# A change to a kernel

A Trainium2 kernel in raw Bass. Each change is traced through the code before it is run; then its result is given, and at the end why.

## The inputs

From the reference program:

~~~python
D_MODEL = 1024
BATCH = 1
SEQ = 512
DEPTH = 2
GRID_W = 64
CTX_LEN = 256
ROPE_BASE = 10000.0
Q_BLOCK = 128
EPS = 1e-6
MLA_HEADS = D_MODEL // 128
MLA_NOPE = 64
MLA_ROPE = 32
MLA_QK = MLA_NOPE + MLA_ROPE
MLA_V = 64
Q_LORA = 3 * D_MODEL // 8
KV_LORA = D_MODEL // 4
MLA_IN = Q_LORA + KV_LORA + MLA_ROPE
CONV_CH = D_MODEL // 2
CONV_K = 31
EVEN_IN = MLA_IN + 2 * CONV_CH
EVEN_OUT = MLA_HEADS * MLA_V + CONV_CH
RW_N = 64
RW_HEADS = D_MODEL // 128
RW_DIM = RW_HEADS * RW_N
DECAY_LORA = 64
ICLR_LORA = 64
GATE_LORA = 128
SHIFT_K = 3
RW_IN = 3 * RW_DIM + 2 * DECAY_LORA + 2 * ICLR_LORA + GATE_LORA
GN_EPS = 64e-5
NA_HEADS = D_MODEL // 128
NA_DIM = 64
WIN_H = 8
WIN_W = 16
NA_IN = 3 * NA_HEADS * NA_DIM
ODD_IN = RW_IN + NA_IN
ODD_OUT = RW_DIM + NA_HEADS * NA_DIM
N_EXPERTS = 16
D_EXPERT = D_MODEL
EC_FACTOR = 2
N_HEADS = 16
HEAD_DIM = D_MODEL // N_HEADS
HD = N_HEADS * HEAD_DIM
ROT_DIM = HEAD_DIM // 4
ROPE_THETA = 500000.0
N_KV_GROUPS = 2
CMP_LEN = 32
def setup_inputs(seed=0):
    out = dict(first_inputs(seed))
    for name, value in second_inputs(seed + 1).items():
        if name != "x":
            out[name + "_2"] = value
    return out
def setup_inputs(seed=0):
    import zlib
    import numpy as np
    out = dict(_drawn_inputs(seed))
    spreads = {}
    factors = {'norm1_g': 3.21,
     'mla_q_norm': 8.0,
     'mla_kv_norm': 7.194,
     'mla_q_g': 8.0,
     'mla_k_g': 8.0,
     'cv_dw_b': 5.405,
     'cv_ln_g': 4.174,
     'cv_ln_b': 8.0,
     'rw_w2': 4.635,
     'rw_k_k': 4.117,
     'rw_k_a': 3.308,
     'rw_r_k': 2.944,
     'rw_gn_g': 5.622,
     'rw_gn_b': 8.0,
     'na_q_g': 8.0,
     'na_k_g': 8.0,
     'na_rpb': 6.93,
     'a_norm_2': 4.938,
     'a_b_f_2': 2.942,
     'a_q_gain_2': 8.0,
     'a_k_gain_2': 7.623,
     'kv_norm_2': 8.0,
     'kc_pe_2': 8.0,
     'vc_pe_2': 63.198,
     'kc_gain_2': 8.0,
     'ks_gain_2': 8.0,
     'kw_gain_2': 8.0,
     'b_norm_2': 8.0,
     'b_b_gate_2': 49.39,
     'b_q_gain_2': 8.0,
     'f_norm_2': 2.744,
     'f_conv_b_2': 5.716}
    for name, (base, spread) in spreads.items():
        noise = np.random.default_rng([zlib.crc32(name.encode()), seed]).standard_normal(out[name].shape)
        drawn = base * np.exp(spread * noise) if base else spread * noise
        out[name] = __import__('jax').numpy.asarray(drawn.astype(out[name].dtype))
    for name, factor in factors.items():
        out[name] = (out[name] * factor).astype(out[name].dtype)
    return out
~~~

## The kernel

This version passes the check below. Parts that the changes do not touch are left out, as marked.

~~~python
from contextlib import ExitStack
import concourse.bass as bass
import numpy as np
from concourse import mybir
F32 = mybir.dt.float32
F32R = mybir.dt.float32r
I32 = mybir.dt.int32
ALU = mybir.AluOpType
ACT = mybir.ActivationFunctionType
AX_X = mybir.AxisListType.X
P = 128
D = 1024
KD = D // P
SEQ = 512
CTX = 256
LT = SEQ // P
CT = CTX // P
NT = LT + CT
TOK = SEQ + CTX
EPS = 1e-6
# ... lines 21 to 24 left out
    turn = 0
    LOW, HALF = 100, 70
    def __init__(self, nc):
        self.nc = nc
    def __enter__(self):
        self.ctx = ExitStack()
# ... lines 31 to 34 left out
    def sb(self, name, shape, dt=F32):
        return self.ctx.enter_context(self.nc.sbuf_tensor(f"{name}_{Stage.turn}", shape, dt))
    def ps(self, name, shape, dt=F32):
        return self.ctx.enter_context(self.nc.psum_tensor(f"{name}_{Stage.turn}", shape, dt))
    def sem(self, name):
        s = self.nc.alloc_semaphore(f"{name}_{Stage.turn}", num=self.next)
        self.next += 1
        self.sems.append(s)
        return s
    def block(self):
        self.ctx.enter_context(ExitStack())
        return self.ctx.enter_context(self.nc.Block(no_gpsimd_drain=True))
# ... lines 47 to 51 left out
    def __init__(self, eng, sem):
        self.eng, self.sem, self.n = eng, sem, 0
# ... lines 54 to 70 left out
def modulation(nc, cT, ada_w, ada_b, modT, gates, mod_dram, ident, first=(), rest=()):
    W, HK, NL, NP = 512, KD // 2, 4, 3
# ... lines 73 to 80 left out
        land = st.sb("ada_landing", [P, NL, HK, W])
        wh, wl = (st.sb(f"ada_{n}", [P, NP, HK, W], F32R) for n in ("hi", "lo"))
        mod = st.sb("mod", [2, 6 * D])
        bias = st.sb("ada_bias", [2, 6 * D])
# ... lines 85 to 185 left out
def norm_turn(nc, x, width, outT, segments, ident, keep=None, lowT=None):
    K = width // P
    tiles = [t for s in segments for t in range(s[0], s[0] + s[1])]
    n = len(tiles)
    t0 = tiles[0]
    with Stage(nc) as st:
        junk = st.sb("squares", [P, width])
        xn = keep if keep is not None else st.sb("normed", [P, n, width])
        ss = st.sb("sum_squares", [P, n])
        rms = st.sb("mean_square", [P, n])
        rt = st.sb("root", [P, n])
        rs = st.sb("inverse_root", [P, n])
        ps = [st.ps(f"turn_ps{i}", [P, 512]) for i in range(4)]
        squared = st.sem("squared")
        mean_ready = st.sem("mean_ready")
        root_ready = st.sem("root_ready")
# ... lines 202 to 212 left out
        def _(act):
            for i, t in enumerate(tiles):
                if i:
                    act.wait_ge(squared, i)
                nc.scalar.activation(junk[:, :], x[:, t, 0:width], ACT.Square, accum_out=ss[:, i:i + 1]) \
                    .then_inc(squared, 1)
            act.wait_ge(mean_ready, 1)
            nc.scalar.activation(rt[:, :], rms[:, :], ACT.Sqrt).then_inc(root_ready, 1)
            if lowT is not None:
                u = 0
                for first, count, gain, shift in segments:
                    for k in range(K):
# ... lines 225 to 228 left out
                        else:
                            ins = nc.scalar.activation(to, src, ACT.Identity, scale=gain[:, k:k + 1],
                                                       bias=shift[:, k:k + 1])
# ... lines 232 to 234 left out
        def _(dve):
            dve.wait_ge(squared, n)
            nc.vector.tensor_scalar(rms[:, :], ss[:, :], 1.0 / width, EPS, ALU.mult, ALU.add).then_inc(mean_ready, 1)
            dve.wait_ge(root_ready, 1)
            nc.vector.reciprocal(rs[:, :], rt[:, :]).then_inc(inv_ready, 1)
# ... lines 240 to 268 left out
        def _(pool):
            for u, (first, count, gain, shift, k) in enumerate(units if shifted else ()):
                pool.wait_ge(kept, u + 1)
                nc.gpsimd.tensor_scalar(lowT[:, k, first * P:(first + count) * P], part[:, u % 4, 0:count * P],
                                        shift[:, k:k + 1], None, ALU.add).then_inc(low_ready, 1)
        @block.tensor
        def _(pe):
            u = 0
            for first, count, gain, shift in segments:
                pe.wait_ge(normed, first - t0 + count)
                for k in range(K):
                    if u >= 4:
                        pe.wait_ge(kept, u - 3)
                    for j in range(count):
                        mm = nc.tensor.transpose(ps[u % 4][:, j * P:(j + 1) * P],
# ... lines 284 to 290 stand in the diff
    pieces = [(job, a, min(a + PW, job[2])) for job in jobs for a in range(0, job[2], PW)]
    whole_tiles = sorted({t for job in jobs for t in job[3]}) if whole is not None else []
    def units(piece):
        job, a, b = piece
        if job[0] == "tok":
            return [(t,) for t in job[3]]
        return [(f, r) for f in range(a // P, b // P) for r in job[3]]
    before = [sum(len(units(p)) for p in pieces[:c]) for c in range(len(pieces) + 1)]
    with Stage(nc) as st:
        land = st.sb("w_landing", [P, RING, K, PW])
        wh, wl = (st.sb(f"w_{n}", [P, RING, K, PW], F32R) for n in ("hi", "lo"))
        ps = [st.ps(f"lin_ps{i}", [P, 512]) for i in range(NB)]
        landed = [st.sem(f"w_landed{i}") for i in range(RING)]
        low_landed = [st.sem(f"low_landed{k}") for k in range(K if low_from is not None else 0)]
        beside_done = st.sem("beside_done")
# ... lines 306 to 314 left out
        def _(sp):
            for c, (job, a, b) in enumerate(pieces):
                if c >= RING:
                    sp.wait_ge(split, c - RING + 1)
                sp.dma_start(land[:, c % RING, :, 0:b - a], wv[:, :, job[1] + a:job[1] + b]).then_inc(landed[c % RING], 16)
        @block.gpsimd
        def _(pool):
            for k in range(len(low_landed)):
                pool.dma_start(hl[:, k, :], low_from[:, k, :]).then_inc(low_landed[k], 16)
            for dst, src in beside:
                pool.dma_start(dst, src).then_inc(beside_done, 16)
            if beside:
                pool.wait_ge(beside_done, 16 * len(beside))
# ... lines 328 to 359 left out
        def _(act):
            def hi_part(c):
                if c < len(pieces):
                    _, a, b = pieces[c]
                    act.wait_ge(landed[c % RING], 16 * (c // RING + 1))
                    if c >= RING:
                        act.wait_ge(summed, before[c - RING + 1])
# ... lines 367 to 375 left out
        def _(dve):
            chain = Chain(dve, chained)
            def lo_part(c):
                if c < len(pieces):
                    _, a, b = pieces[c]
                    dve.wait_ge(hi_ready, c + 1)
                    nc.vector.tensor_tensor(wl[:, c % RING, :, 0:b - a], land[:, c % RING, :, 0:b - a],
                                            wh[:, c % RING, :, 0:b - a].bitcast(F32), ALU.subtract).then_inc(split, 1)
            lo_part(0)
            for i, t in enumerate(whole_tiles):
                cols = slice(t * P, (t + 1) * P)
                dve.wait_ge(rows_hi, i + 1)
                nc.vector.tensor_tensor(hl[:, :, cols], whole[:, :, cols], hh[:, :, cols].bitcast(F32), ALU.subtract) \
                    .then_inc(rows_split, 1)
            for c in range(1, RING):
                lo_part(c)
            u = 0
            for c, piece in enumerate(pieces):
                job, a, b = piece
                for unit in units(piece):
                    dve.wait_ge(summed, u + 1)
                    if job[0] == "tok":
                        ins = job[4](ps[u % NB][:, 0:b - a], chain, *unit, a, b)
                    else:
                        ins = job[4](ps[u % NB][:, 0:unit[1][1] - unit[1][0]], chain, *unit)
# ... lines 401 to 406 stand in the diff
    chunks = [(job, g) for job in jobs for g in range(2)]
    with Stage(nc) as st:
        land = st.sb("w_landing", [P, NL, HK, 512])
        wh, wl = (st.sb(f"w_{n}", [P, NP, HK, 512], F32R) for n in ("hi", "lo"))
        ps = [[st.ps(f"lin_ps{i}_{t}", [P, 512]) for t in range(B)] for i in range(2)]
        landed = [st.sem(f"w_landed{i}") for i in range(NL)]
# ... lines 413 to 419 left out
        rows = [sum(len(j[2]) for j in jobs[:n]) for n in range(len(jobs) + 1)]
        @block.sync
        def _(sp):
            for c, ((c0, width, _, _), g) in enumerate(chunks):
                if c >= NL:
                    sp.wait_ge(split, c - NL + 1)
                sp.dma_start(land[:, c % NL, :, 0:width], wv[g][:, :, c0:c0 + width]).then_inc(landed[c % NL], 16)
        @block.tensor
        def _(pe):
            for c, ((c0, width, tiles, _), g) in enumerate(chunks):
                n = c // 2
                pe.wait_ge(split, c + 1)
                if n >= 2 and g == 0:
                    pe.wait_ge(kept, rows[n - 1])
# ... lines 434 to 444 left out
        def _(act):
            for c, ((c0, width, _, _), g) in enumerate(chunks):
                act.wait_ge(landed[c % NL], 16 * (c // NL + 1))
# ... lines 448 to 452 left out
        def _(dve):
# ... lines 454 to 459 left out
            def keep_rows(n):
                c0, width, tiles, keep = jobs[n]
                for i, t in enumerate(tiles):
                    if i < len(tiles) - 1:
                        dve.wait_ge(summed, rows[n] - n + i + 1)
                    else:
                        dve.wait_ge(used, 2 * n + 2)
                    keep(ps[n % 2][i][:, 0:width], chain, t).then_inc(kept, 1)
# ... lines 468 to 473 left out
def head_norm(nc, z, tiles, heads, dim, gain, pre=None, rope=None, scale=1.0):
    n = len(tiles)
    with Stage(nc) as st:
        sq = st.sb("squares", [P, n, heads, dim])
        ss = st.sb("sum_squares", [P, n, heads])
        rt = st.sb("root", [P, n, heads])
        assembled = st.sem("assembled")
        squared = st.sem("squared")
        mean_ready = st.sem("mean_ready")
        root_ready = st.sem("root_ready")
# ... lines 484 to 495 left out
        def _(act):
            if pre:
                act.wait_ge(assembled, 1)
            for i, t in enumerate(tiles):
                nc.scalar.activation(sq[:, i], z[:, t], ACT.Square).then_inc(squared, 1)
            act.wait_ge(mean_ready, 1)
            nc.scalar.activation(rt[:, :, :], ss[:, :, :], ACT.Sqrt).then_inc(root_ready, 1)
        @block.vector
        def _(dve):
# ... lines 505 to 522 left out
            if rope:
                rtiles, c0, halves, w, cos, sin = rope
                W = halves * 2 * w
# ... lines 526 to 544 left out
def turn(nc, jobs, ident, split=False):
# ... lines 546 to 623 left out
def attention(nc, units, ident, scale, dv=64, beside=()):
# ... lines 625 to 638 left out
        scored = st.sem("scored")
# ... lines 640 to 752 left out
def glu_padded(nc, a, gate, hp, pad):
    with Stage(nc) as st:
# ... lines 755 to 758 left out
        def _(act):
            nc.scalar.activation(gate, gate, ACT.Sigmoid).then_inc(sig, 1)
# ... lines 761 to 768 left out
def depthwise_steps(nc, hp, w, bias, acc):
    CK, CC = w.shape[2], hp.shape[1]
# ... lines 771 to 784 left out
def layer_norm_rows(nc, x, tiles, width):
    n = len(tiles)
    with Stage(nc) as st:
        stats = st.sb("stats", [P, n, 6])
        mv = st.sb("mean_var", [P, n, 2])
        rt = st.sb("root", [P, n])
        var_ready = st.sem("var_ready")
        root_ready = st.sem("root_ready")
# ... lines 793 to 795 left out
        def _(act):
            act.wait_ge(var_ready, 1)
            nc.scalar.activation(rt[:, :], rt[:, :], ACT.Sqrt).then_inc(root_ready, 1)
        @block.vector
        def _(dve):
            chain = Chain(dve, chained)
            for i, t in enumerate(tiles):
                last = nc.vector.bn_stats(stats[:, i, :], x[:, t, 0:width])
            chain(last)
            for i in range(n):
                last = nc.vector.bn_aggr(mv[:, i, :], stats[:, i, :])
            chain(last)
            nc.vector.tensor_scalar(rt[:, :], mv[:, :, 1], EPS, None, ALU.add).then_inc(var_ready, 1)
            dve.wait_ge(root_ready, 1)
# ... lines 810 to 813 left out
def silu_turn(nc, x, tiles, width, outT, gain, bias, ident):
    K = width // P
    groups = [tiles[i:i + 4] for i in range(0, len(tiles), 4)]
    with Stage(nc) as st:
# ... lines 818 to 821 left out
        jobs = [(k, g) for g in groups for k in range(K)]
# ... lines 823 to 831 left out
        def _(act):
            for u, (k, g) in enumerate(jobs):
                act.wait_ge(turned, u + 1)
                nc.scalar.activation(outT[:, k, g[0] * P:(g[-1] + 1) * P], ps[u % 4][:, 0:len(g) * P], ACT.Silu,
                                     bias=bias[:, k:k + 1], scale=gain[:, k:k + 1]).then_inc(kept, 1)
N_EXP = 16
def expert_rows(nt):
    LR = 2 * SEQ // N_EXP
    CR = 2 * CTX // N_EXP if nt > LT else 0
    return LR, CR, [(0, LT, 0, LR)] + ([(LT, CT, LR, LR + CR)] if CR else [])
def modulated_gains(nc, g, modT, part, gm):
    def steps(chain):
# ... lines 844 to 850 stand in the diff
    R = LR + CR
    RT = R if CR else P
    rows_of = [0] * LT + [1] * (nt - LT)
    NROW = 2 if CR else 1
    E = N_EXP
    HK, QK, NL, NP = KD // 2, KD // 4, 4, 3
    order = [(w, 0, q) for w in (w1, w3) for q in range(4)]
    for e in range(1, E):
        order += [(w1, e, q) for q in range(4)] + [(w3, e, q) for q in range(4)] + [(w2, e - 1, q) for q in range(4)]
    order += [(w2, E - 1, q) for q in range(4)]
    G1, GE = 8, 12
# ... lines 862 to 879 stand in the diff
        left = st.sb("left", [E, nt * P])
        topv = st.sb("top_values", [E, R])
        top8 = st.sb("top_index", [E, R], mybir.dt.uint32)
# ... lines 883 to 885 left out
        nT = st.sb("normedT", [P, KD, nt * P])
        with nc.sbuf_tensor(f"normed_rows_{i}", [P, nt, D], F32) as h:
            pass
        wl = [st.sb(f"w_lo{c}", [P, QK, D], F32R) for c in range(NP)]
        p1 = st.ps("gate_ps", [P, D])
        p3 = st.ps("up_ps", [P, D])
        py = st.ps("down_ps", [P, D])
# ... lines 893 to 902 stand in the diff
        a_turned, top_ready, top_turned = st.sem("affinity_turned"), st.sem("top_ready"), st.sem("top_turned")
        idx_ready = st.sem("tokens_ready")
        chained = st.sem("chained")
# ... lines 906 to 924 left out
        def _(sp):
            def load(g):
                w, e, q = order[g]
                if g >= NL:
                    sp.wait_ge(split, g - NL + 1)
# ... lines 930 to 939 stand in the diff
            for t in range(nt):
                sp.wait_ge(h_ready, t + 1)
                sp.dma_start(tile_rows(t, h_dram), h[:, t, :]).then_inc(h_stored, 16)
            for row, (t0, n, r0, r1) in enumerate(seqs):
                sp.dma_start(g2r[r0:r1, :], mod_dram[row, 5 * D:6 * D].partition_broadcast(r1 - r0)) \
                    .then_inc(g2_landed, 16)
            for t in range(nt):
                sp.dma_start(tile_rows(t, sum_dram), x[:, t, :]).then_inc(x_stored, 16)
            for g in range(NL, len(order)):
                load(g)
            sp.wait_ge(y_added, 16 * E)
            for t in range(nt):
                sp.dma_start(x[:, t, :], tile_rows(t, sum_dram)).then_inc(x_back, 16)
            sp.wait_ge(x_back, 16 * nt)
        @block.gpsimd
        def _(pool):
# ... lines 956 to 960 left out
            pool.wait_ge(h_stored, 16 * nt)
            gather(0)
            gather(1)
            pool.wait_ge(x_stored, 16 * nt)
# ... lines 965 to 971 left out
                nc.gpsimd.indirect_dma_start(out=sum_dram,
                                             out_offset=bass.IndirectOffsetOnAxis(ap=idx[:, e:e + 1], axis=0),
                                             in_=ys[e % 2], in_offset=None, compute_op=ALU.add).then_inc(y_added, 16)
# ... lines 975 to 980 stand in the diff
                    pe.wait_ge(n_kept, 2 * (t - 1))
                for k in range(KD):
# ... lines 983 to 995 stand in the diff
            mm.then_inc(a_turned, 1)
            pe.wait_ge(top_ready, 1)
            nc.tensor.transpose(misc[1][0:R, 0:E], topv[:, :], ident[0:E, 0:E])
            nc.tensor.transpose(misc[1][0:R, E:2 * E], topi[:, :], ident[0:E, 0:E]).then_inc(top_turned, 1)
            def turn_rows(e):
                pe.wait_ge(gathered[e % 2], 16 * (e // 2 + 1))
                for half in range(2):
                    for kk in range(HK):
                        k = half * HK + kk
                        mm = nc.tensor.transpose(misc[half][:, kk * R:(kk + 1) * R], rows[e % 2][:, k * P:(k + 1) * P],
                                                 ident[0:R, 0:R])
                    mm.then_inc(rows_turned, 1)
            def quarter(out, v, g):
                pe.wait_ge(split, g + 1)
                q, c = order[g][2], g % NP
                for kk in range(QK):
                    k = q * QK + kk
                    first, last = k == 0, k == KD - 1
                    for n in range(2):
                        cols = slice(n * 512, (n + 1) * 512)
                        nc.tensor.matmul(out[0:R, cols], v[0][:, k, :], wh[c][:, kk, cols], start=first, stop=False,
                                         skip_group_check=True)
                        nc.tensor.matmul(out[0:R, cols], v[0][:, k, :], wl[c][:, kk, cols], start=False, stop=False,
                                         skip_group_check=True)
# ... lines 1020 to 1057 left out
        def _(act):
            def hi_part(g):
                if g >= len(order):
                    return
                act.wait_ge(landed[g % NL], 16 * (g // NL + 1))
                if g >= NP:
                    act.wait_ge(used, g - NP + 1)
                nc.scalar.activation(wh[g % NP][:, :, :], land[g % NL][:, :, :], ACT.Copy).then_inc(hi_ready, 1)
# ... lines 1066 to 1069 left out
                                         ps[half][:, 0:HK * width].rearrange("p (k r) -> p k r", k=HK)[:, :, 0:R],
                                         ACT.Copy).then_inc(done, 1)
            def silu(e):
                act.wait_ge(used, (4 if e == 0 else G1 + (e - 1) * GE + 4))
# ... lines 1074 to 1091 stand in the diff
                hi_part(g)
            turned_hi(misc, R, xs[0], 0, rows_turned, xs_hi)
            for g in range(NP, G1):
                hi_part(g)
# ... lines 1096 to 1113 left out
        def _(dve):
# ... lines 1115 to 1117 left out
            def lo_part(g):
# ... lines 1119 to 1121 left out
                tt(wl[g % NP][:, :, :], land[g % NL][:, :, :], wh[g % NP][:, :, :].bitcast(F32), ALU.subtract) \
# ... lines 1123 to 1129 left out
            def hidden(e, used_up):
                dve.wait_ge(silu_ready, e + 1)
                dve.wait_ge(used, used_up)
                tt(hid[0:R, :], p3[0:R, :], hid[0:R, :], ALU.mult).then_inc(hid_ready, 1)
            def rows_out(e, used_up):
                dve.wait_ge(used, used_up)
                if e >= 2:
# ... lines 1137 to 1154 stand in the diff
            dve.wait_ge(scored, 1)
            chain(nc.vector.tensor_reduce(m[:, :], pl, AX_X, ALU.max))
            tt(ex[:, :, :], pl, m[:, :].unsqueeze(2).broadcast_to(wide), ALU.subtract).then_inc(ready, 1)
            dve.wait_ge(expd, 1)
            chain(nc.vector.tensor_reduce(s[:, :], ex[:, :, :], AX_X, ALU.add))
            chain(nc.vector.reciprocal(s[:, :], s[:, :]))
# ... lines 1161 to 1177 left out
            dve.wait_ge(h_stored, 16 * nt)
# ... lines 1179 to 1188 left out
            for f in range(E - 1):
# ... lines 1190 to 1195 left out
                hidden(f + 1, g0 + 8)
# ... lines 1197 to 1202 left out
                rows_out(f, g0 + GE)
            turned_lo(misc, RT, hT[0], hT[1], E - 1, hid_hi, hid_kept)
            lo_part(G1 + GE * (E - 1) + 3)
# ... lines 1206 to 1212 stand in the diff
        def sb(name, shape, c=ctx):
            return c.enter_context(nc.sbuf_tensor(name, shape, F32))
        with nc.sbuf_tensor("h1T_low_0", [P, KD, TOK], F32R) as hl:
            pass
        catT = sb("mixedT", [P, KD, TOK])
        with ExitStack() as c1:
            gm = sb("gm1_0", [P, 2, KD], c1)
            U = sb("mla_in", [P, NT, QL + KVL + RD], c1)
            modulated_gains(nc, d["norm1_g"][:, 0, :], modT, 1, gm)
            tiles = list(range(NT))
            M = QL + KVL + RD
            with ExitStack() as c2:
                A = sb("conv_a", [P, 4, TOK], c2)
                G = sb("conv_gate", [P, 4, TOK], c2)
                with nc.sbuf_tensor("h1T_0", [P, KD, TOK], F32R) as hT:
# ... lines 1228 to 1234 left out
                           [("tok", 0, M, tiles, keepU),
                            ("feat", M, CONV, [(0, SEQ), (SEQ, TOK)], keepF(A)),
                            ("feat", M + CONV, CONV, [(0, SEQ), (SEQ, TOK)], keepF(G))])
# ... lines 1238 to 1241 left out
            V = sb("kv_0", [P, NT, H8, 128], c1)
            Z = sb("qk_0", [P, NT, H8, DQ], c1)
# ... lines 1244 to 1262 left out
            def assemble(chain):
                last = nc.vector.tensor_copy(Z[:, :, :, 0:64].rearrange("p t h d -> p (t h) d"),
                                             V[:, :, :, 0:64].rearrange("p t h d -> p (t h) d"))
                for t in tiles:
                    last = nc.vector.tensor_copy(Z[:, t, :, 64:DQ], U[:, t, QL + KVL:].unsqueeze(1)
# ... lines 1268 to 1273 left out
            for h in range(H8):
                for t in range(NT):
                    lo, hi = (0, NT) if t < LT else (LT, NT)
# ... lines 1277 to 1280 left out
                    units.append((mms, n, [V[:, j, h, 64:128] for j in range(lo, hi)], O[:, t, h * 64:(h + 1) * 64]))
            acc = U[:, :, :].rearrange("p t m -> p (t m)")[:, 0:4 * TOK].rearrange("p (c t) -> p c t", c=4)
            attention(nc, units, ident, DQ ** -0.5, beside=depthwise_steps(nc, hp, cst["cv_w"], cst["cv_b"], acc))
            cr = vr[:, :, 0:CONV]
            turn(nc, [([acc[:, c, t * P:(t + 1) * P] for c in range(4)], cr[:, t, :], None) for t in tiles], ident)
            layer_norm_rows(nc, cr, tiles, CONV)
# ... lines 1287 to 1294 stand in the diff
            nc.sbuf_tensor(f"mixedT_lo_{Stage.turn}", [P, K, n], F32R) as hl:
        turns = [0]
        def keep(ps, chain, t, a, b):
            to = x[:, t, a:b]
            i = turns[0] % 2
# ... lines 1300 to 1306 stand in the diff
    linear_split(nc, hh, hl, w, [(c, 512, tiles, keep(c)) for c in (0, 512)], RING=2)
def store_rows(nc, x, out, n):
    with Stage(nc) as st:
# ... lines 1310 to 1312 left out
        def _(sp):
            sp.dma_start(out.rearrange("o (t p) d -> p (o t) d", p=P), x[:, 0:n, :]).then_inc(stored, 16)
            sp.wait_ge(stored, 16)
RC = P
NCHUNK = TOK // RC
LEVELS = 7
RW = 512
DECAY = float(np.exp(-0.5))
def wkv_direction(nc, back, LW, CC, AD, U, kk, V, Y, S, em, etm, mid, spare, spare2, cst):
# ... lines 1322 to 1335 left out
    LC = LV - 1
    with Stage(nc) as st:
# ... lines 1338 to 1350 left out
        Z0, MT, QB, QK = ([buf(f"{n}{g}") for g in range(2)] for n in ("XT", "MT", "QBT", "QKT"))
        Z = (Z0, [spared(5 + g) for g in range(2)])
# ... lines 1353 to 1740 left out
        keepm = st.sb("keep", [P, 4 * TOK])
# ... lines 1742 to 1793 left out
def head_unit_keys(nc, U, kk, T, cst):
    with Stage(nc) as st:
# ... lines 1796 to 1801 left out
        root = st.sem("root_ready")
# ... lines 1803 to 1806 left out
        def _(dve):
# ... lines 1808 to 1815 left out
            dve.wait_ge(root, 1)
# ... lines 1817 to 1827 left out
        def _(act):
# ... lines 1829 to 1831 left out
            nc.scalar.activation(inv[:, :, :], inv[:, :, :], ACT.Sqrt).then_inc(root, 1)
GN_EPS = 64e-5
def group_norm_gate(nc, Y, T, d, gn_g, gn_b, catT, ident):
    with Stage(nc) as st:
# ... lines 1836 to 1843 left out
        root = st.sem("root_ready")
# ... lines 1845 to 1849 left out
        def _(sp):
            sp.dma_start(g2[:, :], d["rw_g2"]).then_inc(landed, 16)
        @block.scalar
        def _(act):
            act.wait_ge(var, 1)
            nc.scalar.activation(va[:, :], va[:, :], ACT.Sqrt).then_inc(root, 1)
        @block.vector
        def _(dve):
# ... lines 1858 to 1869 left out
            dve.wait_ge(root, 1)
            chain(nc.vector.reciprocal(va[:, :], va[:, :]))
            chain(tt(y3, y3, va[:, :].unsqueeze(2).broadcast_to(wide), ALU.mult))
            rows = [P, LT, RW]
# ... lines 1874 to 1878 left out
            for k in range(4):
                dve.wait_ge(turned, k + 1)
                nc.vector.tensor_copy(catT[:, k, :], ps[k][:, :])
        @block.tensor
        def _(pe):
# ... lines 1884 to 1887 left out
            pe.wait_ge(done, LT)
            for k in range(4):
                for t in range(LT):
# ... lines 1891 to 1904 stand in the diff
        hh = ctx.enter_context(nc.sbuf_tensor("h1T_hi_1", [P, KD, TOK], F32R))
        low_dram = nc.dram_tensor("h1T_low_1", (P, KD, TOK), F32R).ap()
        x_kept = nc.dram_tensor("x_kept", (P, LT, D), F32).ap()
        modulated_gains(nc, d["norm1_g"][:, 1, :], modT, 1, gm)
        with ExitStack() as c1:
            VN = sb("na_v", [P, NT, NAD], c1)
            Q = x[:, LT:NT, :].rearrange("p t (u v) -> p (t u) v", v=NAD)
            K = catT[:, :, :].rearrange("p k t -> p (k t)")[:, 0:NT * NAD].rearrange("p (t v) -> p t v", v=NAD)
            def keep(buf):
                return lambda ps, chain, t, a, b: nc.vector.tensor_copy(buf[:, t, a:b], ps)
            with nc.sbuf_tensor("h1T_low_1a", [P, KD, TOK], F32R) as hl:
                norm_turn(nc, x, D, hh, [(0, LT, gm[:, 0, :], modT[:, 0, :, 0]), (LT, CT, gm[:, 1, :], modT[:, 0, :, 1])],
                          ident, lowT=hl)
                linear(nc, (hh, hl), KD, d["od_w_in"],
                       [("tok", RWI, 512, tiles[:LT], keep(Q)), ("tok", RWI + 512, 512, tiles, keep(K)),
                        ("tok", RWI + 1024, 512, tiles, keep(VN))],
                       beside=[(low_dram, hl[:, :, :]), (x_kept, x[:, 0:LT, :])])
# ... lines 1922 to 1929 left out
            with ExitStack() as c2:
                bias = sb("na_bias", [P, H8, NDR, 64], c2)
# ... lines 1932 to 1946 left out
        U = sb("rk", [P, 8, TOK])
        T = sb("lora_in", [P, 3, TOK])
        V = sb("v_rows", [P, NT, RW])
        VF = x[:, 0:LT, :].rearrange("p t d -> p (t d)")[:, 0:4 * TOK].rearrange("p (j t) -> p j t", j=4)
        with nc.sbuf_tensor("h1T_low_1b", [P, KD, TOK], F32R) as hl:
# ... lines 1952 to 1965 left out
            linear(nc, (hh, hl), KD, d["od_w_in"],
                   [("feat", 0, 512, rg, shifted(U, 0, 0)), ("feat", 512, 512, rg, shifted(U, 4, 4)),
                    ("feat", 1024, 512, rg, shifted(VF, 0, 8)), ("feat", 1536, 384, rg, shifted(T, 0, 12))], RING=2,
                   low_from=low_dram)
            turn(nc, [([VF[:, j, t * P:(t + 1) * P] for j in range(4)], V[:, t, :], None) for t in tiles], ident)
        kk, LW = hT[:, 0:4, :], hT[:, 4:8, :]
        with ExitStack() as c1:
# ... lines 1973 to 1978 left out
            with ExitStack() as c2:
                CC, AD = (sb(n, [P, 4, TOK], c2) for n in ("log_w_sum", "rate"))
# ... lines 1981 to 1984 left out
                for dr in range(2):
                    vector_steps(nc, lambda chain: nc.vector.memset(S[:, :, :], 0.0))
                    decay_and_rate(nc, dr, T, LW, CC, AD, em, etm, mid, d, cst)
                    wkv_direction(nc, dr == 1, LW, CC, AD, U, kk, V, Y, S[:, :, :], em, etm, mid,
                                  catT[:, 0:4, :], x[:, 0:LT, :], cst)
            gn = sb("gn", [P, 2, RW], c1)
# ... lines 1991 to 1997 stand in the diff
    with Stage(nc) as st:
        fT = st.sb("fT", [H16, SEQ])
        ab = st.sb("abs", [H16, SEQ])
        ex = st.sb("exp", [H16, SEQ])
        ones = st.sb("ones", [H16, SEQ])
# ... lines 2003 to 2017 left out
        def _(act):
            act.wait_ge(absed, 1)
            nc.scalar.activation(ex[:, :], ab[:, :], ACT.Exp, scale=-1.0).then_inc(exped, 1)
            act.wait_ge(exped, 1)
            nc.scalar.activation(ex[:, :], ex[:, :], ACT.Ln, bias=1.0).then_inc(logged, 1)
# ... lines 2023 to 2049 left out
def forgetting(nc, d, x, cst):
    ident = cst["ident"]
    tiles = list(range(LT))
    with ExitStack() as ctx:
        def sb(name, shape, c=ctx):
            return c.enter_context(nc.sbuf_tensor(name, shape, F32))
        def sbr(name, shape, c=ctx):
            return c.enter_context(nc.sbuf_tensor(name, shape, F32R))
        hs = sbr("haT", [P, 2, KD, SEQ])
        hh, hl = hs[:, 0], hs[:, 1]
        qs = hs[:, :, :, :].rearrange("p a k t -> p (a k) t")
        V, Q = (sb(n, [P, LT, D]) for n in ("fa_v", "fa_q"))
        c1 = ctx.enter_context(ExitStack())
        K = sb("fa_k", [P, LT, D], c1)
# ... lines 2064 to 2067 left out
        def keep(buf, c, w=512):
            return lambda ps, chain, t: nc.vector.tensor_copy(buf[:, t, c:c + w], ps)
        jobs = [(i * D + c, 512, tiles, keep(b, c)) for i, b in enumerate((Q, K, V)) for c in (0, 512)]
# ... lines 2071 to 2079 left out
        for buf, gain, scale in ((Q, "a_q_gain", 0.125), (K, "a_k_gain", 1.0)):
            head_norm(nc, buf[:, :, :].rearrange("p t (h d) -> p t h d", h=H16), tiles, H16, 64, cst[gain],
                      scale=scale)
# ... lines 2083 to 2094 left out
def conv_ffn(nc, d, layer, x, cst):
    ident = cst["ident"]
    fw, fb = cst["f_conv_w"][:, layer], cst["f_conv_b"][:, layer]
    NL, NP, UP = 4, 3, 2 * F_TILES
# ... lines 2099 to 2101 left out
        hh, hl = (ctx.enter_context(nc.sbuf_tensor(f"ffn_inT_{n}{layer}", [P, KD, SEQ], F32R)) for n in ("hi", "lo"))
        norm_turn(nc, x, D, hh, [(0, LT, cst["f_norm"][:, layer, :], None)], ident, lowT=hl)
        st = ctx.enter_context(Stage(nc))
        gh, gl = (st.sb(f"hidden_{n}", [P, F_TILES, SEQ], F32R) for n in ("hi", "lo"))
        land = st.sb("w_chunks", [P, NL, D])
# ... lines 2107 to 2117 left out
        hid = st.sem("hidden_ready")
# ... lines 2119 to 2259 left out
        hid = st.sb("cmp_hidden", [P, 2, 2, 2, 32])
# ... lines 2261 to 2338 left out
        scored = st.sem("scored")
# ... lines 2340 to 2412 left out
def sparse_attention(nc, d, x, cst):
    ident = cst["ident"]
    tiles = list(range(LT))
    with ExitStack() as ctx:
        def sb(name, shape, c=ctx):
            return c.enter_context(nc.sbuf_tensor(name, shape, F32))
# ... lines 2419 to 2429 left out
        def keep(buf, c=0, w=P):
# ... lines 2431 to 2471 left out
        hh, hl = hs[:, 0], hs[:, 1]
        qs = hs[:, :, :, :].rearrange("p a k t -> p (a k) t")
        norm_turn(nc, x, D, hh, [(0, LT, cst["b_norm"], None)], ident, lowT=hl)
        Q = sb("nb_q", [P, LT, D])
        linear_split(nc, hh, hl, d["b_w_in"], [(c, 512, tiles, keep(Q, c, 512)) for c in (0, 512)] +
                     [(D, 48, tiles, keep(gt, 0, 48))])
        head_norm(nc, Q[:, :, :].rearrange("p t (h d) -> p t h d", h=H16), tiles, H16, 64, cst["b_q_gain"],
                  scale=0.125, rope=(tiles, 0, 1, 8, cos[:, :, :], sin[:, :, :]))
# ... lines 2480 to 2517 left out
def build(nc, d, out, until=99, start=0):
    with ExitStack() as ctx:
        def sb(name, shape, dt=F32):
            return ctx.enter_context(nc.sbuf_tensor(name, shape, dt))
# ... lines 2522 to 2524 left out
        cst = {n: sb(n, list(d[n].shape)) for n in names}
# ... lines 2526 to 2528 left out
        loads = [(x[:, 0:LT, :], d["x"].rearrange("(t p) d -> p t d", p=P)),
                 (x[:, LT:NT, :], d["ctx"].rearrange("(t p) d -> p t d", p=P))]
        loads += [(cst[n][...], d[n]) for n in names if n not in ("conds", "ident")]
        loads += [(cst[n][...], d[n].partition_broadcast(P)) for n in wide]
        needed = [(cst[n][...], d[n]) for n in ("conds", "ident")]
        cst = {n: a[...] for n, a in cst.items()}
        d = dict(d) | {"norm1_g": cst["norm1_g"]}
        for i in range(2):
            with ExitStack() as c0:
                modT = c0.enter_context(nc.sbuf_tensor(f"modT{i}", [P, 2, KD, 2], F32))
                gates = c0.enter_context(nc.sbuf_tensor(f"gates{i}", [P, 2 - i, D], F32))
                mod_dram = nc.dram_tensor(f"mod_rows_{i}", (2, 6 * D), F32).ap()
# ... lines 2541 to 2555 stand in the diff
            conv_ffn(nc, d, 0, x, cst)
        if until >= 7 and start < 7:
            sparse_attention(nc, d, x, cst)
# ... lines 2559 to 2561 left out
def host_inputs(a):
# ... lines 2563 to 2565 left out
    o["x"], o["ctx"] = a["x"][0], a["ctx"][0]
# ... lines 2567 to 2596 left out
    before = (i[:, None] < i[None, :]).astype(np.float32)
# ... lines 2598 to 2637 left out
    Stage.turn = 0
# ... lines 2639 to 2644 left out
~~~

## The check

Each version is built for the chip and then run in the instruction-level simulator with its race detector on. The run must end, and the outputs must be finite and agree with the reference within bounds. A version can fail by a data race, a semaphore race, a deadlock, NaN or inf, wrong values, a read of memory that it has not written, or a refusal by the build. The simulator fills memory that was never written with NaN and refuses most reads of bytes that still belong to an earlier tile.

## Change 1, to the kernel above

~~~diff
--- before.py
+++ after.py
@@ -284,7 +284,7 @@
                                                  xn[:, first - t0 + j, k * P:(k + 1) * P], ident)
                     mm.then_inc(turned, 1)
                     u += 1
-def linear(nc, h, K, w, jobs, RING=3, whole=None, low_from=None, beside=()):
+def linear(nc, h, K, w, jobs, RING=3, whole=None, low_from=None, beside=(), then=None):
     hh, hl = h
     PW, NB = 256, 8
     wv = w.rearrange("(k p) n -> p k n", p=P)
@@ -401,6 +401,9 @@
                     ins.then_inc(kept, 1)
                     u += 1
                 lo_part(c + RING)
+                if c == 1 and then is not None:
+                    dve.wait_ge(beside_done, 16 * len(beside))
+                    then()
 def linear_split(nc, hh, hl, w, jobs, RING=3):
     HK, NL, NP, B = KD // 2, RING, RING, 4
     wv = w.rearrange("(g k p) n -> g p k n", p=P, k=HK)
@@ -844,7 +847,21 @@
         for row in range(2):
             nc.vector.tensor_tensor(gm[:, row, :], g, modT[:, part, :, row], ALU.mult)
     vector_steps(nc, steps)
-def mixture(nc, d, i, x, nt, mod_dram, cst):
+class RowGains:
+    def __init__(self, nc, ctx, d, i, rows, mod_dram):
+        self.nc, self.rows = nc, rows
+        self.shared = ctx.enter_context(nc.sbuf_tensor(f"gains_then_rows_{Stage.turn}", [P, 4, D], F32))
+        self.hid = ctx.enter_context(nc.sbuf_tensor(f"gain_then_hidden_{Stage.turn}", [P, D], F32))
+        self.gain, self.shift = self.shared[:, 0:2, :], self.shared[:, 2:4, :]
+        self.loads = [(self.hid[:, :], d["norm2_g"][i].partition_broadcast(P))]
+        for r in range(rows):
+            self.loads.append((self.gain[:, r, :], mod_dram[r, 4 * D:5 * D].partition_broadcast(P)))
+            self.loads.append((self.shift[:, r, :], mod_dram[r, 3 * D:4 * D].partition_broadcast(P)))
+    def combine(self):
+        for r in range(self.rows):
+            self.nc.vector.scalar_tensor_tensor(out=self.gain[:, r, :], in0=self.gain[:, r, :], scalar=1.0,
+                                                in1=self.hid[:, :], op0=ALU.add, op1=ALU.mult)
+def mixture(nc, d, i, x, nt, mod_dram, cst, gains):
     ident = cst["ident"]
     w1, w3, w2 = d["moe_w1"][i], d["moe_w3"][i], d["moe_w2"][i]
     LR, CR, seqs = expert_rows(nt)
@@ -862,18 +879,18 @@
     h_dram = nc.dram_tensor(f"normed_dram_{i}", (nt * P, D), F32).ap()
     sum_dram = nc.dram_tensor(f"summed_dram_{i}", (nt * P, D), F32).ap()
     with Stage(nc) as st:
-        land = [st.sb(f"w_quarter{c}", [P, QK, D]) for c in range(NL)]
+        land = [st.sb(f"w_quarter{c}", [P, QK, D]) for c in range(nt // 2)]
+        st.sb("gains_of_the_stage_before", [P, 5, D])
+        land += [st.sb(f"w_quarter{c}", [P, QK, D]) for c in range(nt // 2, NL)]
         wh = [st.sb(f"w_hi{c}", [P, QK, D], F32R) for c in range(NP)]
         xs = [st.sb(f"rowsT{c}", [P, KD, R], F32R) for c in range(2)]
         hT = [st.sb(f"hiddenT{c}", [P, KD, R], F32R) for c in range(2)]
-        hid = st.sb("hidden", [P, D])
+        hid, shared, gain, shift = gains.hid, gains.shared, gains.gain, gains.shift
         g2r = st.sb("row_gain", [R, D])
-        shared = st.sb("gains_then_rows", [P, 4, D])
-        gain, shift = shared[:, 0:2, :], shared[:, 2:4, :]
         rows, ys = [shared[0:R, c, :] for c in range(2)], [shared[0:R, 2 + c, :] for c in range(2)]
-        ng = hid
         rw = st.sb("router", [P, KD, E])
         ss, rs = (st.sb(n, [P, nt]) for n in ("sum_squares", "inverse_root"))
+        eps = st.sb("eps", [P, 1])
         junk = st.sb("squares", [P, D])
         ex = st.sb("affinity", [P, nt, E])
         m, s = st.sb("row_max", [P, nt]), st.sb("row_sum", [P, nt])
@@ -893,10 +910,10 @@
         misc = [st.ps(f"misc_ps{c}", [P, 512]) for c in range(2)]
         pl = misc[0][:, 0:nt * E].rearrange("p (t e) -> p t e", e=E)
         landed = [st.sem(f"quarter_landed{c}") for c in range(NL)]
-        consts = st.sem("gains_landed")
         router_landed = st.sem("router_landed")
         g2_landed = st.sem("row_gain_landed")
-        squared, mean_ready, root_ready = st.sem("squared"), st.sem("mean_ready"), st.sem("root_ready")
+        squared, root_ready = st.sem("squared"), st.sem("root_ready")
+        eps_ready = st.sem("eps_ready")
         h_ready, h_stored, x_stored = st.sem("h_ready"), st.sem("h_stored"), st.sem("x_stored")
         n_turned, n_kept, scored = st.sem("normed_turned"), st.sem("normed_kept"), st.sem("scored")
         ready, expd, soft = st.sem("logits_ready"), st.sem("exp_ready"), st.sem("softmax_ready")
@@ -930,10 +947,6 @@
                 src = w[e, q * QK * P:(q + 1) * QK * P, :]
                 sp.dma_start(land[g % NL][:, :, :], src.rearrange("(k p) n -> p k n", p=P)) \
                     .then_inc(landed[g % NL], 16)
-            sp.dma_start(ng[:, :], d["norm2_g"][i].partition_broadcast(P)).then_inc(consts, 16)
-            for r in range(NROW):
-                sp.dma_start(gain[:, r, :], mod_dram[r, 4 * D:5 * D].partition_broadcast(P)).then_inc(consts, 16)
-                sp.dma_start(shift[:, r, :], mod_dram[r, 3 * D:4 * D].partition_broadcast(P)).then_inc(consts, 16)
             sp.dma_start(rw[:, :, :], d["moe_router"][i].rearrange("(k p) e -> p k e", p=P)).then_inc(router_landed, 16)
             for g in range(NL):
                 load(g)
@@ -975,6 +988,14 @@
         @block.tensor
         def _(pe):
             bank = (p3, py)
+            def logits(t):
+                if t == 0:
+                    pe.wait_ge(router_landed, 16)
+                pe.wait_ge(n_kept, 2 * t + 2)
+                for k in range(KD):
+                    mm = nc.tensor.matmul(pl[:, t, :], nT[:, k, t * P:(t + 1) * P], rw[:, k, :],
+                                          start=(k == 0), stop=(k == KD - 1), skip_group_check=True)
+                return mm
             for t in range(nt):
                 pe.wait_ge(h_ready, t + 1)
                 if t >= 2:
@@ -983,13 +1004,9 @@
                     mm = nc.tensor.transpose(bank[t % 2][:, k * P:(k + 1) * P], h[:, t, k * P:(k + 1) * P], ident)
                     if k % HK == HK - 1:
                         mm.then_inc(n_turned, 1)
-            pe.wait_ge(router_landed, 16)
-            for t in range(nt):
-                pe.wait_ge(n_kept, 2 * t + 2)
-                for k in range(KD):
-                    mm = nc.tensor.matmul(pl[:, t, :], nT[:, k, t * P:(t + 1) * P], rw[:, k, :],
-                                          start=(k == 0), stop=(k == KD - 1), skip_group_check=True)
-            mm.then_inc(scored, 1)
+                if t:
+                    logits(t - 1)
+            logits(nt - 1).then_inc(scored, 1)
             pe.wait_ge(soft, 1)
             for t in range(nt):
                 mm = nc.tensor.transpose(p1[0:E, t * P:(t + 1) * P], ex[:, t, :], ident)
@@ -1074,18 +1091,24 @@
                 if e:
                     act.wait_ge(hid_turned, 2 * e)
                 nc.scalar.activation(hid[0:R, :], p1[0:R, :], ACT.Silu).then_inc(silu_ready, 1)
-            for t in range(nt):
+            def root(t):
                 if t:
                     act.wait_ge(squared, t)
                 nc.scalar.activation(junk[:, :], x[:, t, :], ACT.Square, accum_out=ss[:, t:t + 1]).then_inc(squared, 1)
-            act.wait_ge(mean_ready, 1)
-            nc.scalar.activation(rs[:, :], ss[:, :], ACT.Sqrt).then_inc(root_ready, 1)
+                act.wait_ge(squared, t + 1)
+                nc.scalar.activation(rs[:, t:t + 1], ss[:, t:t + 1], ACT.Sqrt, bias=eps[:, :], scale=1.0 / D) \
+                    .then_inc(root_ready, 1)
+            act.wait_ge(eps_ready, 1)
+            for t in range(min(3, nt)):
+                root(t)
             for t in range(nt):
                 for half in range(2):
                     act.wait_ge(n_turned, 2 * t + half + 1)
                     nc.scalar.activation(nT[:, half * HK:(half + 1) * HK, t * P:(t + 1) * P],
                                          (p3, py)[t % 2][:, half * 512:(half + 1) * 512]
                                          .rearrange("p (k r) -> p k r", k=HK), ACT.Copy).then_inc(n_kept, 1)
+                if t + 3 < nt:
+                    root(t + 3)
             act.wait_ge(ready, 1)
             nc.scalar.activation(ex[:, :, :], ex[:, :, :], ACT.Exp).then_inc(expd, 1)
             for g in range(NP):
@@ -1137,18 +1160,12 @@
                     dve.wait_ge(y_added, 16 * (e - 1))
                 nc.vector.scalar_tensor_tensor(out=ys[e % 2], in0=py[0:R, :], scalar=gall[:, e:e + 1],
                                                in1=g2r[0:R, :], op0=ALU.mult, op1=ALU.mult).then_inc(y_ready, 1)
-            dve.wait_ge(consts, 16 * (1 + 2 * NROW))
-            for r in range(NROW):
-                last = nc.vector.scalar_tensor_tensor(out=gain[:, r, :], in0=gain[:, r, :], scalar=1.0, in1=ng[:, :],
-                                                      op0=ALU.add, op1=ALU.mult)
-            chain(last)
+            nc.vector.memset(eps[:, :], EPS).then_inc(eps_ready, 1)
             if RT > R:
                 nc.vector.memset(hid[R:RT, :], 0.0)
-            dve.wait_ge(squared, nt)
-            nc.vector.tensor_scalar(ss[:, :], ss[:, :], 1.0 / D, EPS, ALU.mult, ALU.add).then_inc(mean_ready, 1)
-            dve.wait_ge(root_ready, 1)
-            chain(nc.vector.reciprocal(rs[:, :], rs[:, :]))
             for t in range(nt):
+                dve.wait_ge(root_ready, t + 1)
+                chain(nc.vector.reciprocal(rs[:, t:t + 1], rs[:, t:t + 1]))
                 chain(nc.vector.scalar_tensor_tensor(out=h[:, t, :], in0=x[:, t, :], scalar=rs[:, t:t + 1],
                                                      in1=gain[:, rows_of[t], :], op0=ALU.mult, op1=ALU.mult))
                 tt(h[:, t, :], h[:, t, :], shift[:, rows_of[t], :], ALU.add).then_inc(h_ready, 1)
@@ -1206,7 +1223,7 @@
             rows_out(E - 1, G1 + GE * (E - 1) + 4)
 QL, KVL, RD, DQ = 384, 256, 32, 96
 CONV = 512
-def even_layer(nc, d, x, modT, gates, cst, rows):
+def even_layer(nc, d, x, modT, gates, cst, mod_dram):
     ident = cst["ident"]
     seg = lambda g: [(0, LT, g, None), (LT, CT, g, None)]
     with ExitStack() as ctx:
@@ -1287,8 +1304,11 @@
             silu_turn(nc, cr, tiles, CONV, catT[:, 4:8, :], cst["cv_g"], cst["cv_lb"], ident)
             turn(nc, [([O[:, t, k * P:(k + 1) * P] for t in ts], catT[:, k, ts[0] * P:(ts[-1] + 1) * P], None)
                       for ts in (range(LT), range(LT, NT)) for k in range(4)], ident)
-        add_gated(nc, catT, KD, d["ev_w_out"], x, list(range(NT)), lambda t: gates[:, 0 if t < LT else 1, :])
-def add_gated(nc, inT, K, w, x, tiles, gate):
+        gains = RowGains(nc, ctx, d, 0, 2, mod_dram)
+        add_gated(nc, catT, KD, d["ev_w_out"], x, list(range(NT)), lambda t: gates[:, 0 if t < LT else 1, :], gains.loads,
+                  gains.combine)
+        return gains
+def add_gated(nc, inT, K, w, x, tiles, gate, beside, then):
     n = inT.shape[2]
     with nc.sbuf_tensor(f"gated_{Stage.turn}", [P, 2, 256], F32) as tmp, \
             nc.sbuf_tensor(f"mixedT_hi_{Stage.turn}", [P, K, n], F32R) as hh, \
@@ -1300,7 +1320,7 @@
             turns[0] += 1
             chain(nc.vector.tensor_tensor(tmp[:, i, 0:b - a], ps, gate(t)[:, a:b], ALU.mult))
             return nc.vector.tensor_tensor(to, to, tmp[:, i, 0:b - a], ALU.add)
-        linear(nc, (hh, hl), K, w, [("tok", 0, D, tiles, keep)], RING=3 if n == TOK else 2, whole=inT)
+        linear(nc, (hh, hl), K, w, [("tok", 0, D, tiles, keep)], whole=inT, beside=beside, then=then)
 def add_split(nc, hh, hl, w, x, tiles):
     def keep(c):
         return lambda ps, chain, t: nc.vector.tensor_tensor(x[:, t, c:c + 512], x[:, t, c:c + 512], ps, ALU.add)
@@ -1891,14 +1911,14 @@
                     mm = nc.tensor.transpose(ps[k][:, t * P:(t + 1) * P], Y[:, t, k * P:(k + 1) * P], ident)
                 mm.then_inc(turned, 1)
 NDR = 14
-def odd_layer(nc, d, x, modT, gates, cst):
+def odd_layer(nc, d, x, modT, gates, cst, mod_dram):
     ident = cst["ident"]
     RWI, NAD = 1920, 512
     tiles = list(range(NT))
-    with ExitStack() as ctx:
+    with ExitStack() as outer, ExitStack() as ctx:
         def sb(name, shape, c=ctx):
             return c.enter_context(nc.sbuf_tensor(name, shape, F32))
-        catT = sb("mixedT_1", [P, KD, SEQ])
+        catT = sb("mixedT_1", [P, KD, SEQ], outer)
         gm = sb("gm1_1", [P, 2, KD])
         with nc.sbuf_tensor("h1T_1", [P, KD, TOK], F32) as hT:
             pass
@@ -1991,7 +2011,10 @@
             load_all(nc, [(gn[:, 0, :], d["gn_g"].partition_broadcast(P)), (gn[:, 1, :], d["gn_b"].partition_broadcast(P)),
                           (x[:, 0:LT, :], x_kept)])
             group_norm_gate(nc, Y, T, d, gn[:, 0, :], gn[:, 1, :], catT, ident)
-        add_gated(nc, catT, KD, d["od_w_out"], x, tiles[:LT], lambda t: gates[:, 0, :])
+        ctx.close()
+        gains = RowGains(nc, outer, d, 1, 1, mod_dram)
+        add_gated(nc, catT, KD, d["od_w_out"], x, tiles[:LT], lambda t: gates[:, 0, :], gains.loads, gains.combine)
+        return gains
 F_TILES = 2816 // P
 NCMP = (SEQ - 32) // 16 + 1
 def forget_sums(nc, F, b_f, negs, ident):
@@ -2541,15 +2564,15 @@
                 if i == 0 and start < 2:
                     modulation(nc, cst["conds"], d["ada_w"][0], d["ada_b"][0], modT, gates, mod_dram, cst["ident"],
                                needed, loads)
-                    even_layer(nc, d, x, modT, gates, cst, None)
+                    gains = even_layer(nc, d, x, modT, gates, cst, mod_dram)
                     if until >= 2:
-                        mixture(nc, d, 0, x, NT, mod_dram, cst)
+                        mixture(nc, d, 0, x, NT, mod_dram, cst, gains)
                 if i == 1 and start < 4 and until >= 3:
                     modulation(nc, cst["conds"], d["ada_w"][1], d["ada_b"][1], modT, gates, mod_dram, cst["ident"])
                     if start < 3:
-                        odd_layer(nc, d, x, modT, gates, cst)
+                        odd_layer(nc, d, x, modT, gates, cst, mod_dram)
                     if until >= 4:
-                        mixture(nc, d, 1, x, LT, mod_dram, cst)
+                        mixture(nc, d, 1, x, LT, mod_dram, cst, gains)
         if until >= 5 and start < 5:
             forgetting(nc, d, x, cst)
         if until >= 6 and start < 6:
~~~

### Trace

1. Hunks in order.
- `linear`: new `then`; after piece c == 1 the vector queue waits `beside_done` and calls it.
- New `RowGains`: SBUF `shared` [P,4,D] and `hid` [P,D], DMA loads, `combine`.
- `mixture` tiles: takes `gains`; `land` is split around a placeholder [P,5,D]; `hid`, `shared`, `gain`, `shift` come from `gains`; new `eps`.
- Semaphores: `consts` and `mean_ready` removed, `eps_ready` added.
- sync: gain loads removed.
- tensor: logits interleaved with transposes.
- scalar: Square and Sqrt per tile, with bias `eps` and scale 1/D.
- vector: combine removed, reciprocal per tile.
- `even_layer` and `add_gated`: gains allocated, loaded and returned; RING always 3.
- `odd_layer`: `outer` stack, `ctx.close()`, gains returned.
- `build`: the calls.

2. `linear` with `then`. D/256 = 4 pieces, so c == 1 occurs. With two rows `loads` has 1+4 = 5 DMAs, and the wait is 16*5 = 80, the full count. With one row there are 3 DMAs and the wait is 48. The pool queue issues them with `.then_inc(beside_done, 16)` and no printed dependency on the vector queue. At 80 every load has landed, since no other increment feeds the semaphore. `combine` then reads `gain` and `hid`, both loaded. Rows 0 and 1 of `gain` are disjoint, so the two vector instructions need no wait between them. `hid` [P,D] and `gain` are both SBUF tensors starting at partition 0, with scalar 1.0 an immediate: legal.

3. RING = 3 in the odd `add_gated`. Landing is 3*8*256*4 = 24 KiB and the two split buffers 48 KiB; with 16 KiB `catT`, 20 KiB gains, 32 KiB hi/lo and 2 KiB `tmp` this is 142 KiB beside `x` (24 KiB) and the constants. The even case is 166 KiB plus 24 plus gates and constants; the constants' sizes are not printed, so that total cannot be formed.

4. Layer 0 lifetime. `gains` lives on `even_layer`'s `ctx`, which closes on return, so `mixture` uses handles whose space has been given back. Is it covered? Call the stack top after `modT` and `gates` base0. `catT` is 8*768*4 = 24576 bytes, so `shared` lies at base0+24576 to +40960 and `hid` at +40960 to +45056. In `mixture` nt = 6, so nt//2 = 3 quarters of 2*1024*4 = 8192 bytes make 24576, and the placeholder takes 20480. It covers exactly both tiles, given stack placement, and no instruction names it. Layer 0 is consistent.

5. The tensor queue. Transposes for t go to `bank[t % 2]`, `p3` or `py`; logits go to `misc[0]`, a different bank. `logits(t-1)` waits `n_kept` 2t, which the scalar queue reaches after copying tile t-1, and that needs only `n_turned` from earlier transposes. At t = 2 the wait is `n_kept` 2, before `logits(1)`; at t = 5 it is 8. Each logits group starts by clearing the bank's written bits, but the earlier groups in the bank are already complete, and the PSUM page of the Trainium skill says only bits, not data, are cleared. No loss.

6. The scalar queue. root(0), root(1), root(2) run first; root(3) follows the copies of tile 0. The vector queue's tile 3 waits `root_ready` 4; tile 0 needs only `root_ready` 1, so the copies of tile 0 are reachable. For t = 1, `act.wait_ge(squared, 1)` guards `junk`, and `squared` 2 guards the accumulator before Sqrt. `eps` is written by the vector memset and awaited through `eps_ready`. No cycle appears. The vector `reciprocal` is chained before its use as scalar.

7. The second call in `build`. Layer 0 has `gains = even_layer(...)`. Layer 1 has `odd_layer(nc, d, x, modT, gates, cst, mod_dram)` with no assignment, though `odd_layer` ends with `return gains`. Then `mixture(nc, d, 1, x, LT, mod_dram, cst, gains)` runs. Which object is it? The name still holds layer 0's `RowGains`; the layer-1 one is dropped. So `hid`, `shared`, `gain` and `shift` in the second mixture are the old addresses base0+24576 onward.

8. Where those lie in layer 1. `gates` is [P, 2-i, D]: 8192 bytes for i = 0, 4096 for i = 1; `modT` is unchanged. So base1 = base0-4096. With nt = 4, `land` has 2 quarters (16384) and then the placeholder at base1+16384 = base0+12288 to base0+32768. `land[2]` is then base0+32768 to +40960 and `land[3]` base0+40960 to +49152. Old `shared` rows 0 and 1 (+24576 to +32768) fall in the placeholder, rows 2 and 3 fall on `land[2]`, and old `hid` (+40960 to +45056) falls on `land[3]`. The placeholder protects layer 1's own gains, which nobody reads.

9. Is anything ordering the accesses? The sync queue issues `rw`, then `for g in range(NL): load(g)`; g < 4 takes no wait, so DMAs write `land[2]` and `land[3]` at once. The vector queue has R = 64, RT = 128, so after the `eps` memset it executes `nc.vector.memset(hid[R:RT, :], 0.0)`, a write to partitions 64 to 127 of bytes that `land[3]`'s DMA is filling. No printed wait on `landed[3]` precedes it. Two writers are unordered on every schedule.

10. Next accesses. For t = 0 the vector queue reads `shift[:, 0, :]`, which is row 2 of `shared`, +32768 to +36864, under `land[2]`'s DMA, again with no wait on `landed[2]`. It also reads `gain[:, 0, :]` at +24576 to +28672; in layer 1's tile that is offset 12288, its row 3 (`shift` row 1), which a one-row `RowGains` never loads. That is leftover or unwritten data, so even without the detector the normalised rows would be wrong. Later `rows` and `ys` through `gather` would also write over `land[2]`.

11. Weighing. Layer 0 closes; its riskiest access, the gains kept past their stack, is covered by the placeholder. Layer 1 uses the wrong object. The earliest event is the memset of `hid[64:128]` against the DMA into `land[3]`, followed by the shift read against `land[2]`; the stale gain read (G) and wrong values (F) come after. The addresses rest on stack placement, which step 4's exact fit supports. The forecast is a data race in the second mixture, with G as the runner-up.

Verdict before the run: it fails with a data race (chance of passing: 3 in 100).

### Result

The version read memory that it had not written, or went out of bounds.

~~~text
RuntimeError: Attempt to read data for sbuf tensor gains_then_rows_18 (id: 110) accessed memory that's potentially conflicting with
  - h1T_1 (line 1923, 
~~~

## Why change 1 failed

Another version passed the same check. Against the failing version:

~~~diff
--- before.py
+++ after.py
@@ -2570,7 +2570,7 @@
                 if i == 1 and start < 4 and until >= 3:
                     modulation(nc, cst["conds"], d["ada_w"][1], d["ada_b"][1], modT, gates, mod_dram, cst["ident"])
                     if start < 3:
-                        odd_layer(nc, d, x, modT, gates, cst, mod_dram)
+                        gains = odd_layer(nc, d, x, modT, gates, cst, mod_dram)
                     if until >= 4:
                         mixture(nc, d, 1, x, LT, mod_dram, cst, gains)
         if until >= 5 and start < 5:
~~~

The cause is one dropped return value. `odd_layer` ends with `return gains`, but `build` calls `odd_layer(nc, d, x, modT, gates, cst, mod_dram)` and keeps nothing. The next call, `mixture(nc, d, 1, x, LT, mod_dram, cst, gains)`, therefore gets layer 0's `RowGains`, whose SBUF was given back when `even_layer` returned.

Assuming stack placement, old `shared` starts at base0+24576. Layer 1's base is 4096 lower, since `gates` shrinks to one row. After `catT` (16384 bytes) and `gm` (64), `h1T_1` covers base0+12352 to +36928, so it covers old `gain` row 0, at +24576 to +28672. In layer 1's new `shared` those bytes are row 3, which `rows` = 1 never loads. The message, printed only up to its first entry, names this pair: `gains_then_rows_18` read, `h1T_1` in the way. The read is likely the first `scalar_tensor_tensor` with `in1=gain[:, rows_of[t], :]`.

The rule that a read must not hit another tile's bytes is the checker's. The line `gains = odd_layer(...)` cures the fault: the mixture then uses layer 1's own `shared` and `hid`, which were loaded and combined, and the placeholder after two quarters covers the two exactly. A chip would be harmed: by the code, rows would be scaled by values that are not layer 1's gain (not run).

The trace in hindsight. Steps 7 and 10 reached the cause and the read that likely fails; step 11 ranked it second. It put the `hid[R:RT, :]` memset against `land[3]`'s DMA first, and assumed that the race detector would speak before the read check. It also placed the `shift` read before the `gain` read, which is false: in the printed loop the `scalar_tensor_tensor` with `in1=gain[:, rows_of[t], :]` comes before the `tt` that reads `shift`. The run reported the read; the message does not show whether the race would also be reported (not run).

Step 10 called the bytes "leftover or unwritten data" and did not ask whose. The hunk in `odd_layer` prints `catT`, `gm` and `h1T_1` in allocation order, so the overlap with old `gain` row 0 could be added up, which names the tile in the message.

Step 10 also errs in saying that `rows` and `ys` "through `gather`" fall on `land[2]`. `rows` are `shared` rows 0 and 1, inside the placeholder; only `ys`, rows 2 and 3, fall there, and the printed code has `rows_out` write them. The overlaps of steps 8 to 10 arise from the stale object, so the passing version does not have them.

To carry over. When a change passes a buffer object from one stage to a later one, check at every call site that the returned object is the one bound, and work out which tile has since taken the old object's bytes.
